# A change to a kernel

A Trainium2 kernel in raw Bass. Each change is traced through the code before it is run; then its result is given, and at the end why.

## The inputs

From the reference program:

~~~python
D_MODEL = 1024
BATCH = 1
SEQ = 1024
DEPTH = 2
DEC_BATCH = 8
DEC_SEQ = 1
PAST_LEN = 1024
PAGE_SIZE = 128
HEAD_DIM = 64
N_HEADS_EVEN = D_MODEL // HEAD_DIM
HEADS_A = N_HEADS_EVEN // 2
HEADS_B = N_HEADS_EVEN - HEADS_A
D_A = HEADS_A * HEAD_DIM
D_B = HEADS_B * HEAD_DIM
D_MIX_EVEN = D_A + D_B
P_EVEN = 3 * D_A + HEADS_A + 3 * D_B
SCALE = HEAD_DIM ** -0.5
ROPE_DIM = HEAD_DIM // 4
ROPE_THETA = 500000.0
Q_BLOCK = 128
DILATIONS = (1, 4, 16)
DIL_BAND = 128
WIN_MAX = DIL_BAND * max(DILATIONS)
CHUNK = 128
D_C = D_MODEL
C_GROUPS = 8
C_GROUP_DIM = D_C // C_GROUPS
D_FF = -(-8 * D_MODEL // (3 * 256)) * 256
N_EVEN = (DEPTH + 1) // 2
N_ODD = DEPTH // 2
NORM_EPS = 1e-6
kernel_name = 'fox_dilated_gmlp_hybrid_step'
~~~

The reference program's inputs, by name, type and shape:

~~~text
x_prompt: float32 [1, 1024, 1024]
x_sample: float32 [8, 1, 1024]
cache_a_k: float32 [1, 80, 128, 8, 64]
cache_a_v: float32 [1, 80, 128, 8, 64]
cache_a_logf: float32 [1, 80, 128, 8]
state_b_k: float32 [1, 8, 1024, 8, 64]
state_b_v: float32 [1, 8, 1024, 8, 64]
page_table: int32 [8, 8]
norm_mix: float32 [2, 1024]
norm_ffn: float32 [2, 1024]
w_in_even: float32 [1, 1024, 3080]
b_forget: float32 [1, 8]
g_q_a: float32 [1, 64]
g_k_a: float32 [1, 64]
g_q_b: float32 [1, 64]
g_k_b: float32 [1, 64]
w_out_even: float32 [1, 1024, 1024]
w_in_c: float32 [1, 1024, 2048]
g_v_c: float32 [1, 1024]
b_v_c: float32 [1, 1024]
w_spatial: float32 [1, 8, 128, 128]
b_spatial: float32 [1, 8, 128]
w_out_c: float32 [1, 1024, 1024]
w_gate_up: float32 [2, 1024, 5632]
w_down: float32 [2, 2816, 1024]
~~~

## The kernel

This version passes the check below. Parts that the changes do not touch are left out, as marked.

~~~python
from contextlib import ExitStack
import concourse.bass as bass
from concourse import mybir
ALU = mybir.AluOpType
ACT = mybir.ActivationFunctionType
AX = mybir.AxisListType.X
F32 = mybir.dt.float32
F32R = mybir.dt.float32r
I32 = mybir.dt.int32
RMAX = bass.bass_isa.ReduceOp.max
P = 128
D = 1024
KT = D // P
SEQ = 1024
NS = 8
T = NS + SEQ
TT = 1 + SEQ // P
HEADS = 8
HD = 64
DH = HEADS * HD
FF = 2816
FT = FF // P
GF = 2
STEPS = FT // GF
PAGES = 8
N_PHYS = 80
EPS = 1e-6
SCALE = HD ** -0.5
NEG = -1e30
BLOCKS = [(0, NS + 3 * P), (NS + 3 * P, 3 * P), (NS + 6 * P, 2 * P)]
NB = len(BLOCKS)
RAW = 2
SPL = 6
# ... lines 34 to 39 stand in the diff
    return NS if tt == 0 else P
def positive_wait(eng, sem, value):
    if not isinstance(value, int) or value > 0:
        eng.wait_ge(sem, value)
class Counted:
    def __init__(self, sem, start):
        self.sem, self.start = sem, start
# ... lines 47 to 52 stand in the diff
        body(i)
def build(nc, a):
    with ExitStack() as ctx:
        used = [nc.sbuf_base]
        ctx.enter_context(nc.sbuf_tensor("arena", [P, (nc.sbuf_usable_end - nc.sbuf_base) // 4 - 16], F32))
        def place(name, shape, dt=F32):
            n = 1
            for s in shape[1:]:
                n *= s
            off = (used[0] + 31) // 32 * 32
            used[0] = off + 4 * n
            assert used[0] <= nc.sbuf_usable_end, (name, used[0], nc.sbuf_usable_end)
            return nc.alloc_sbuf_tensor_at(name, shape, dt, offset=off)
        def sem(name):
            return ctx.enter_context(nc.semaphore(name))
        def sems(name, n):
            return [sem(f"{name}{j}") for j in range(n)]
        ident = place("ident", [P, P])
        ones = place("ones", [P, P])
        tri = place("tri", [P, P])
        gains = place("gains", [P, 4, KT])
        gv = place("gv", [P, KT])
        bv = place("bv", [P, KT])
# ... lines 76 to 81 stand in the diff
        Xh = place("Xh", [P, KT, T], F32R)
        Xl = place("Xl", [P, KT, T], F32R)
        overlay = used[0]
        raw = [place(f"raw{j}", [P, 1024]) for j in range(RAW)]
        Wh = [place(f"Wh{j}", [P, 1024], F32R) for j in range(SPL)]
        Wl = [place(f"Wl{j}", [P, 1024], F32R) for j in range(SPL)]
        stage_memory = used[0]
        BW = BLOCKS[0][1]
        sq = [place(f"sq{j}", [P, BW]) for j in range(2)]
        acc_sq = [place(f"acc_sq{j}", [P, BW]) for j in range(NB)]
        root = [place(f"root{j}", [P, BW]) for j in range(2)]
# ... lines 93 to 95 left out
        NX = 4
        xs_memory = used[0]
        xs = [place(f"xs{j}", [P, D]) for j in range(NX)]
        NZ = 3
# ... lines 100 to 106 left out
        gqk = place("gqk", [P, 4, HD])
        cs = place("cs", [P, 2, TT, 32])
# ... lines 109 to 114 stand in the diff
        sg = place("sg", [P, NB, BLOCKS[0][1]])
        hf = place("hf", [P, NB, BLOCKS[0][1]])
        used[0] = stage_memory
        VM = place("VM", [P, SEQ // P, D])
# ... lines 119 to 125 left out
        b00 = place("b00", [P, KT])
        vsT = place("vsT", [P, KT, NS])
# ... lines 128 to 144 stand in the diff
        lsum = [place(f"lsum{j}", [P, 16]) for j in range(2)]
        rl = place("rl", [P, 16])
# ... lines 147 to 154 stand in the diff
        oS = place("oS", [P, KT, NS])
        used[0] = lfp_memory
        Lb = place("Lb", [P, LOG, HEADS])
        Lm = place("Lm", [P, 2, HEADS])
        LM = place("LM", [P, 2, HEADS])
        Lp = place("Lp", [P, LOG, HEADS])
        dl = place("dl", [P, 2, HEADS])
        drl = place("drl", [P, 2, HEADS])
# ... lines 163 to 172 stand in the diff
        q_prompt = nc.dram_tensor("q_prompt", (2, SEQ, DH), F32).ap()
        q_sample = nc.dram_tensor("q_sample", (2, NS, DH), F32).ap()
        c_dram = nc.dram_tensor("c_dram", (HEADS, SEQ), F32).ap()
        qkv_prompt = [q_prompt, a["k_prompt"], a["v_prompt"]]
        qkv_sample = [q_sample, a["k_sample"], a["v_sample"]]
        const_in = sem("const_in")
        eps_set = sem("eps_set")
        x_in = sems("x_in", NX)
        xt_lo, xt_hi = sem("xt_lo"), sem("xt_hi")
        xt_act, xt_dve = sem("xt_act"), sem("xt_dve")
        raw_in = sems("raw_in", RAW)
        split_high, split_done, w_used = sem("split_high"), sem("split_done"), sem("w_used")
        zero_set = sem("zero_set")
        GU = 2 * NB * GF
        HB = NB * GF
        DN = NB * KT
# ... lines 189 to 201 stand in the diff
            if shape:
                dst = dst.rearrange("p (a b) -> p a b", a=shape)
            with nc.allow_non_contiguous_dma("512-byte and longer runs"):
                return sp.dma_start(dst, src).then_inc(raw_in[slot % RAW], 16)
        def rows(w, k0, nk, c0, nc_):
            return w[k0 * P:(k0 + nk) * P, c0:c0 + nc_].rearrange("(k p) n -> p k n", p=P)
# ... lines 208 to 213 left out
        def load_ffn(sp, base, layer):
            gu, down = a["w_gate_up"][layer], a["w_down"][layer]
            def step(i):
                for t in range(GF):
                    f = i * GF + t
                    for half in range(2):
                        n = 2 * t + half
                        src = gu[:, bass.ds(f * P + half * FF, P)].rearrange("(k p) n -> p k n", p=P)
# ... lines 222 to 232 left out
        def ffn_released(eng, f, i, j):
            if j < 2 * GF:
                f["gu_ps"].wait(eng, i * GU + NB * (j + 1))
            else:
                f["dn_ps"].wait(eng, i * DN + DN)
        def split_unit(pool, n, slot, released):
            h, l, r = Wh[slot % SPL], Wl[slot % SPL], raw[slot % RAW]
            released()
            pool.wait_ge(raw_in[slot % RAW], raw_value(n, slot))
            pool.tensor_tensor(h[:, :], r[:, :], zeros[:, :].to_broadcast([P, 1024]), ALU.add).then_inc(split_high, 1)
            pool.wait_ge(split_high, n + 1)
            pool.tensor_tensor(l[:, :], r[:, :], h[:, :].bitcast(F32), ALU.subtract).then_inc(split_done, 1)
        def raw_value(n, slot):
            return (n - slot % RAW) * (16 // RAW) + 16
        def wh(n):
            return Wh[n % SPL]
        def wl(n):
            return Wl[n % SPL]
# ... lines 251 to 257 stand in the diff
        def norm_square(act, s, t, b, m):
            c0, n = BLOCKS[b]
            s["summed"].wait(act, t - 1)
            act.activation(sq[t % 2][:, 0:n], xT[:, m, c0:c0 + n], ACT.Square).then_inc(s["squared"].sem, 1)
        def norm_add(pool, s, t, b, first):
            n = BLOCKS[b][1]
            s["squared"].wait(pool, t + 1)
            s["summed"].wait(pool, t)
            other = zeros[:, :].to_broadcast([P, n]) if first else acc_sq[b][:, 0:n]
            pool.tensor_tensor(acc_sq[b][:, 0:n], sq[t % 2][:, 0:n], other, ALU.add).then_inc(s["summed"].sem, 1)
        def norm_total(pe, s, b, summed):
            n = BLOCKS[b][1]
            s["summed"].wait(pe, summed)
            s["root"].wait(pe, b - 1)
            nc.tensor.matmul(ps[:, 6 + b % 2, 0:n], ones[:, :], acc_sq[b][:, 0:n], start=True,
# ... lines 273 to 279 stand in the diff
        def norm_rstd(dve, s, b):
            n = BLOCKS[b][1]
            s["root"].wait(dve, b + 1)
            dve.reciprocal(acc_sq[b][:, 0:n], root[b % 2][:, 0:n]).then_inc(s["rstd"].sem, 1)
            s["rstd"].wait(dve, b + 1)
        def norm_scale(dve, s, g, b, m):
            c0, n = BLOCKS[b]
            u = KT * b + m
            s["low_dve" if m % 2 == 0 else "low_pool"].wait(dve, (u - NH) // 2 + 1)
            dve.scalar_tensor_tensor(hs[u % NH][:, 0:n], xT[:, m, c0:c0 + n], gains[:, g, m:m + 1], acc_sq[b][:, 0:n],
                                     ALU.mult, ALU.mult).then_inc(s["scaled"].sem, 1)
        def norm_high(act, s, b, m):
            c0, n = BLOCKS[b]
            u = KT * b + m
            s["scaled"].wait(act, u + 1)
            act.activation(Xh[:, m, c0:c0 + n], hs[u % NH][:, 0:n], ACT.Copy).then_inc(s["high"].sem, 1)
        def norm_low(eng, s, b, m):
            c0, n = BLOCKS[b]
            u = KT * b + m
            s["high"].wait(eng, u + 1)
            eng.tensor_tensor(Xl[:, m, c0:c0 + n], hs[u % NH][:, 0:n], Xh[:, m, c0:c0 + n].bitcast(F32),
                              ALU.subtract).then_inc(s["low_dve" if m % 2 == 0 else "low_pool"].sem, 1)
# ... lines 302 to 310 left out
        def norm_apply_act(act, s, b, between=None):
            for m in range(KT):
                if between:
                    between(m)
                norm_high(act, s, b, m)
        def norm_apply_pool(pool, s, b):
            for m in range(1, KT, 2):
                norm_low(pool, s, b, m)
        def chain(out, pairs, last=None):
            for j, (w, x) in enumerate(pairs):
                ins = nc.tensor.matmul(out, w, x, start=(j == 0), stop=(j == len(pairs) - 1))
            return ins
        def split_products(w_high, w_low, x_high, x_low):
            return [(w_high, x_high), (w_high, x_low), (w_low, x_high)]
        def unit_products(n, c0, w):
            return [pr for k in range(KT)
                    for pr in split_products(Wh[n % SPL][:, k * P:(k + 1) * P], Wl[n % SPL][:, k * P:(k + 1) * P],
                                             Xh[:, k, c0:c0 + w], Xl[:, k, c0:c0 + w])]
        z_ps, z_free, z_squared, z_sum, z_root, z_rs, z_scaled, z_gain, z_rope1, z_done = (
            sem(n) for n in ("z_ps", "z_free", "z_squared", "z_sum", "z_root", "z_rs", "z_scaled", "z_gain", "z_rope1", "z_done"))
        z_out = sems("z_out", NZ)
# ... lines 332 to 338 stand in the diff
                if tt == 0 and k % 2 == 0:
                    pe.wait_ge(split_done, n0 + k // 2 + 1)
                h = Wh[(s0 + k // 2) % SPL][:, (k % 2) * DH:(k % 2 + 1) * DH]
                l = Wl[(s0 + k // 2) % SPL][:, (k % 2) * DH:(k % 2 + 1) * DH]
                xh, xl = Xh[:, k, t0:t0 + P], Xl[:, k, t0:t0 + P]
                nc.tensor.matmul(out, xh, h, start=(k == 0), stop=False)
                nc.tensor.matmul(out, xh, l, start=False, stop=False)
                last = nc.tensor.matmul(out, xl, h, start=False, stop=(k == KT - 1))
# ... lines 347 to 377 stand in the diff
            act.wait_ge(z_done, i * NZT + q + 1)
            act.dma_start(dst, zt[q % NZ][0:r, :]).then_inc(z_out[q % NZ], 16)
        def in_act(act):
            def step(i):
                for c in range(3):
                    for tt in range(TT):
                        q, r = c * TT + tt, token_rows(tt)
                        if c < 2:
                            n = i * 2 * TT + q
                            act.wait_ge(z_ps, i * NZT + q + 1)
# ... lines 388 to 391 left out
                        if c < 2:
                            act.wait_ge(z_sum, n + 1)
# ... lines 394 to 405 stand in the diff
                        p3 = ps[0:r, q % ZB, :].rearrange("p (h e) -> p h e", h=HEADS)
                        if c == 2:
                            positive_wait(dve, z_out[q % NZ], (i * (NZT // NZ) + q // NZ) * 16)
                            dve.wait_ge(z_ps, i * NZT + q + 1)
                            dve.tensor_scalar(z[0:r, :], ps[0:r, q % ZB, :], 1.0, None, ALU.mult).then_inc(z_free, 1)
                            dve.wait_ge(z_free, i * NZT + q + 1)
                            dve.tensor_scalar(ss[0:1, 0:1], z[0:1, 0:1], 1.0, None, ALU.mult).then_inc(z_done, 1)
# ... lines 413 to 415 left out
                        dve.tensor_reduce(ss[0:r, :], zsq[q % 2][0:r, :].rearrange("p (h e) -> p h e", h=HEADS), AX,
                                          ALU.add).then_inc(z_sum, 1)
# ... lines 418 to 424 left out
                        dve.tensor_tensor(z3, z3, gqk[0:r, bass.ds(2 * i + c, 1), :].to_broadcast([r, HEADS, HD]),
                                          ALU.mult).then_inc(z_gain, 1)
# ... lines 427 to 432 left out
                        dve.tensor_tensor(rope_w[0:r, :, 8:16], z3[:, :, 0:8], S2_, ALU.mult).then_inc(z_rope1, 1)
                        dve.wait_ge(z_rope1, n + 1)
                        dve.tensor_tensor(z3[:, :, 0:16], rope_u[0:r], rope_w[0:r], ALU.add).then_inc(z_done, 1)
            peeled_loop(dve, 2, step)
        lg, lg_a = sem("lg"), sem("lg_a")
        lf_out, c_ps, c_out, c_in = sem("lf_out"), sem("c_ps"), sem("c_out"), sem("c_in")
        att_const_in, page_in, lfp_in, db_ps, db = sem("att_const_in"), sem("page_in"), sem("lfp_in"), sem("db_ps"), sem("db")
# ... lines 440 to 465 stand in the diff
            dve.wait_ge(db_ps, 1)
            inner = ps[:, 2, :].rearrange("p (s g h) -> p s g h", s=NS, g=PAGES)
            total = ps[:, 3, :].rearrange("p (s g h) -> p s g h", s=NS, g=PAGES)
            n = done(dve.tensor_scalar(acc[0][:, :, :], ps[:, 4, 0:NS * HEADS].rearrange("p (s h) -> p s h", s=NS),
                                       1.0, None, ALU.mult))
            for j, g in enumerate(reversed(range(PAGES))):
                dve.wait_ge(lg, n)
                dve.tensor_tensor(dbias[:, :, g, :], inner[:, :, g, :], acc[j % 2][:, :, :], ALU.add)
                n = done(dve.tensor_tensor(acc[(j + 1) % 2][:, :, :], total[:, :, g, :], acc[j % 2][:, :, :], ALU.add))
            dve.wait_ge(lg, n)
        def forget_act(act):
            act.wait_ge(lg, 2)
            act.activation(lf_t[2][:, :, :], lf_t[1][:, :, :], ACT.Exp, scale=-1.0).then_inc(lg_a, 1)
# ... lines 479 to 502 stand in the diff
            with nc.allow_non_contiguous_dma("eight values a token"):
# ... lines 504 to 533 stand in the diff
        NSTEP = 16 * PAIRS
# ... lines 535 to 540 left out
        def att_sp(sp):
            for it in range(PAIRS):
                grp, j = it // 4, it % 4
# ... lines 544 to 552 stand in the diff
                    positive_wait(sp, pv_ps, 16 * (it - 1) + 12)
                    sp.dma_start(vp[:, 4:8, :], v_src[:, 4:8, :]).then_inc(v_in2, 16)
                    positive_wait(sp, pv_ps, 16 * it)
                    sp.dma_start(vp[:, 0:4, :], v_src[:, 0:4, :]).then_inc(v_in, 16)
# ... lines 557 to 562 stand in the diff
                    for kind in range(2):
                        cache = a["cache_a_k"] if kind == 0 else a["cache_a_v"]
                        state = a["state_b_k"] if kind == 0 else a["state_b_v"]
                        for slot in range(SLOTS):
                            if kind == 0:
                                positive_wait(sp, dpv_ps, it)
                            else:
                                sp.wait_ge(prod_done, LOG * it + slot + 1 + (slot >= PAGES))
                            if slot < PAGES:
                                page = sp.value_load(pt[0:1, it * PAGES + slot:it * PAGES + slot + 1], min_val=0, max_val=N_PHYS - 1)
                                src = cache[0, bass.ds(page, 1)].rearrange("o t h e -> t (o h e)")
                                sp.dma_start(ring[:, slot, :], src).then_inc(ring_in[slot], 16)
                            else:
                                dil = 4 ** (slot - PAGES)
                                r = min(P, PAGES * P // dil)
                                t0 = PAGES * P - r * dil
                                src = state[0, it, t0:PAGES * P, :, :].rearrange("(r d) h e -> r d (h e)", d=dil)[:, 0, :]
# ... lines 580 to 752 left out
        def att_dve(dve):
# ... lines 754 to 793 left out
            def sample_out(it):
# ... lines 795 to 803 left out
                step(dve.tensor_tensor(do1[:, :, :, :], mine, drl[:, :, :].unsqueeze(2).to_broadcast([P, 2, 4, HEADS]), ALU.mult))
                dve.wait_ge(dch, n + 9)
                step(dve.tensor_tensor(do2[:, :, :, :], do1[:, :, :, :], hsel[:, :, :].unsqueeze(1).to_broadcast([P, 2, 4, HEADS]), ALU.mult))
# ... lines 807 to 812 stand in the diff
                n = P * (qt + 1)
                if it // 4 == 0:
                    b = bias[hh]
# ... lines 816 to 819 left out
                    dve.tensor_tensor(d, d, causal[:, :], ALU.add).then_inc(masked, 1)
# ... lines 821 to 826 stand in the diff
                dve.tensor_tensor_reduce(S2[s % 2][:, 0:n], s_banks(s)[:, 0:n], row, -SCALE, -NEG, ALU.add, ALU.min,
                                         accum_out=mx[:, k:k + 1]).then_inc(s_biased, 1)
                if k == 15 and it < PAIRS - 1:
# ... lines 830 to 852 left out
        ATT_DONE = (osamp, PAIRS + 2)
# ... lines 854 to 1008 left out
        def split_ahead(pool, n):
            if n < UNITS:
                split_unit(pool, n, n, (lambda: wait_released(pool, n - SPL)) if n >= SPL else (lambda: None))
        names = ("g_in g_in2 g_in3 wt_ps wt_done rt_ps rt_done v_ps v_gelu v_sqsum v_stat v_norm mix_ps mix_done vst_ps vst_done "
                 "vs_ps vs_done u_ps u_gelu y_done yh yl cv_out")
        G = {n: sem(n) for n in names.split()}
# ... lines 1015 to 1023 left out
        def gmlp_pe(pe, norm):
# ... lines 1025 to 1036 left out
            for c in range(2):
                for tt in range(TT):
                    q = c * TT + tt
# ... lines 1040 to 1046 stand in the diff
                n = BASE_U + m
                pe.wait_ge(split_done, n + 1)
                for b, (c0, w) in enumerate(BLOCKS):
# ... lines 1050 to 1057 left out
                pe.sem_inc(w_used, 1)
# ... lines 1059 to 1079 left out
        def gmlp_act(act, norm):
# ... lines 1081 to 1086 left out
            for c in range(2):
                for tt in range(TT):
                    q, r = c * TT + tt, token_rows(tt)
                    dst = vs[:, c * DH:(c + 1) * DH] if tt == 0 else VM[:, tt - 1, c * DH:(c + 1) * DH]
# ... lines 1091 to 1093 left out
            for tt in range(TT):
                r = token_rows(tt)
                src = vs[:, :] if tt == 0 else VM[:, tt - 1, :]
# ... lines 1097 to 1120 left out
        def gmlp_dve(dve, norm):
# ... lines 1122 to 1162 left out
            for m in range(KT):
                for b, (c0, w) in enumerate(BLOCKS):
                    j = NB * m + b
                    t0, t1 = (0, 3, 6, 8)[b:b + 2]
# ... lines 1167 to 1172 left out
            for b, (c0, w) in enumerate(BLOCKS):
                for m in range(KT):
                    t0, t1 = (0, 3, 6, 8)[b:b + 2]
                    lo = NS + t0 * P
# ... lines 1177 to 1191 left out
        n1 = NORMS
# ... lines 1193 to 1195 left out
        def _(sp):
            for tt in range(NX):
                src = a["x_sample"] if tt == 0 else a["x_prompt"][(tt - 1) * P:tt * P, :]
                sp.dma_start(xs[tt][0:token_rows(tt), :], src).then_inc(x_in[tt], 16)
            with nc.allow_non_contiguous_dma("small constants, once"):
                for dst, src in ((ident[:, :], a["c_ident"]), (tri[:, :], a["c_uo"][:, 0:P]),
# ... lines 1202 to 1209 left out
                                 (gqk[:, 1, :], a["g_k_a"][0].partition_broadcast(P)),
                                 (gqk[:, 2, :], a["g_q_b"][0].partition_broadcast(P)),
# ... lines 1212 to 1217 stand in the diff
                sp.dma_start(xs[tt % NX][:, :], a["x_prompt"][(tt - 1) * P:tt * P, :]).then_inc(x_in[tt % NX], 16)
# ... lines 1219 to 1233 stand in the diff
            gmlp_sp(sp)
            load_wide(sp, BASE_V + 4, a["w_in_c"][0], D + DH)
            load_narrow(sp, BASE_U, a["w_in_c"][0], 8)
# ... lines 1237 to 1244 left out
        @block.gpsimd
        def _(pool):
# ... lines 1247 to 1270 stand in the diff
            for n in range(BASE_V + SPL, BASE_OC + SPL):
                split_ahead(pool, n)
            residual_pool(pool, BASE_OC, n1[3], lambda n: split_ahead(pool, n))
            ffn_pool(pool, FFN[1], BASE_F1, None)
        def input_ready(eng, b):
            n = (4, 7, 9)[b]
            eng.wait_ge(xt_act, n)
            eng.wait_ge(xt_dve, n)
        @block.tensor
# ... lines 1280 to 1296 stand in the diff
            att_pe(pe)
            pe.wait_ge(*ATT_DONE)
            narrow_pe(pe, BASE_OUT, op_ps, op_free, n1[1])
            ffn_pe(pe, FFN[0], BASE_F0, n1[1], n1[2])
# ... lines 1301 to 1304 left out
            FFN[1]["dn_add"].wait(pe, DN * STEPS)
            for tt in range(TT):
                t0 = token_columns(tt)
                for half, (done, free) in enumerate(((fin_lo, fin_act), (fin_hi, fin_dve))):
                    positive_wait(pe, free, tt - 2)
# ... lines 1310 to 1312 left out
        def finish_half(eng, half):
            done, free = ((fin_lo, fin_act), (fin_hi, fin_dve))[half]
            for tt in range(TT):
                r = token_rows(tt)
                eng.wait_ge(done, tt + 1)
                positive_wait(eng, y_out[tt % 2], 16 * (tt // 2))
                dst, src = yt[tt % 2][0:r, half * 512:(half + 1) * 512], ps[0:r, 3 * half + tt % 3, :]
                if half == 0:
                    eng.activation(dst, src, ACT.Copy).then_inc(free, 1)
# ... lines 1322 to 1324 left out
                    eng.dma_start(out, yt[tt % 2][0:r, :]).then_inc(y_out[tt % 2], 16)
                else:
# ... lines 1327 to 1351 stand in the diff
            ffn_act(act, FFN[0], n1[2])
            gmlp_act(act, n1[2])
            residual_act(act, oc_free, n1[3])
# ... lines 1355 to 1357 left out
        def _(dve):
            dve.memset(eps[:, :], EPS).then_inc(eps_set, 1)
            for tt in range(TT):
                r, t0 = token_rows(tt), token_columns(tt)
                dve.wait_ge(xt_hi, tt + 1)
                dve.tensor_copy(xT[:, 4:8, t0:t0 + r], ps[:, 3 + tt % 3, :].rearrange("p (m t) -> p m t", m=4)[:, :, 0:r]).then_inc(xt_dve, 1)
# ... lines 1364 to 1375 left out
def shape_constants():
# ... lines 1377 to 1379 left out
    tri = (r <= c).astype(f)
    dist = SEQ - P + np.arange(P)[:, None] - np.arange(SEQ)[None, :]
    times = sum(((dist >= 0) & (dist % dil == 0) & (dist <= P * dil)).astype(int) for dil in (1, 4, 16))
    dist_bias = np.where(times > 0, np.log(np.maximum(times, 1)) / SCALE, NEG).astype(f)
    causal = np.where(c <= r, 0.0, NEG).astype(f)
# ... lines 1385 to 1387 left out
    for tt in range(TT):
# ... lines 1389 to 1397 left out
    hsel = np.zeros((P, 4, HEADS), f)
    for ch in range(4):
        for half in range(2):
# ... lines 1401 to 1430 left out
~~~

## The check

Each version is built for the chip and then run in the instruction-level simulator with its race detector on. The run must end, and the outputs must be finite and agree with the reference within bounds. A version can fail by a data race, a semaphore race, a deadlock, NaN or inf, wrong values, a read of memory that it has not written, or a refusal by the build. The simulator fills memory that was never written with NaN and refuses most reads of bytes that still belong to an earlier tile.

## Change 1, to the kernel above

~~~diff
--- before.py
+++ after.py
@@ -34,6 +34,13 @@
 IN_UNITS = 4
 SLOTS = PAGES + 3
 LOG = SLOTS + 2
+BASE_FG, BASE_IN, BASE_OUT = 0, 1, 25
+BASE_F0 = BASE_OUT + 8
+BASE_V = BASE_F0 + 6 * STEPS
+BASE_U = BASE_V + 8
+BASE_OC = BASE_U + 8
+BASE_F1 = BASE_OC + 8
+UNITS = BASE_F1 + 6 * STEPS
 def token_columns(tt):
     return 0 if tt == 0 else NS + (tt - 1) * P
 def token_rows(tt):
@@ -47,6 +54,8 @@
     def wait(self, eng, value):
         if not isinstance(value, int) or value > 0:
             eng.wait_ge(self.sem, value + self.start)
+def is_first(i):
+    return isinstance(i, int) and i == 0
 def peeled_loop(eng, count, body):
     body(0)
     with eng.Fori(1, count) as i:
@@ -76,6 +85,7 @@
         pt = place("pt", [1, NS * PAGES], I32)
         lfp_memory = used[0]
         lfp = place("lfp", [P, NS * PAGES, HEADS])
+        lft = place("lft", [P, TT, HEADS])
         eps = place("eps", [P, 1])
         zeros = place("zeros", [P, 1])
         xT = place("xT", [P, KT, T])
@@ -109,6 +119,8 @@
         bf = place("bf", [P, HEADS])
         used[0] = xs_memory
         fT = place("fT", [HEADS, T])
+        cneg = place("cneg", [HEADS, SEQ])
+        lf_t = [place(f"lf_t{j}", [P, TT, HEADS]) for j in range(4)]
         used[0] = norm_end
         Hh = place("Hh", [P, GF, T], F32R)
         Hl = place("Hl", [P, GF, T], F32R)
@@ -128,17 +140,19 @@
         msT = place("msT", [P, KT, NS])
         vs2 = vs
         used[0] = overlay
-        lft = place("lft", [P, TT, HEADS])
+        assert BASE_OUT % RAW == 1 and BASE_OUT % SPL == 1
         qp = place("qp", [P, 8, P])
         kp = place("kp", [P, 8, P])
         vp = place("vp", [P, 8, P])
+        bias = [place(f"bias{j}", [P, SEQ]) for j in range(2)]
         QT = place("QT", [P, SEQ])
+        dist = place("dist", [P, SEQ])
+        S2 = [place(f"S2{j}", [P, SEQ]) for j in range(2)]
+        qrep = place("qrep", [P, 2, DH])
+        prod = [place(f"prod{j}", [P, DH]) for j in range(2)]
         KTr = place("KTr", [P, SEQ])
-        bias = [place(f"bias{j}", [P, SEQ]) for j in range(2)]
-        dist = place("dist", [P, SEQ])
         causal = place("causal", [P, P])
         score_memory = used[0]
-        S2 = [place(f"S2{j}", [P, SEQ]) for j in range(2)]
         Pr = [place(f"Pr{j}", [P, SEQ]) for j in range(2)]
         PT = [place(f"PT{j}", [P, 8, P]) for j in range(2)]
         mx = place("mx", [P, 16])
@@ -147,8 +161,6 @@
         O = [place(f"O{j}", [P, 8, P]) for j in range(2)]
         ring = place("ring", [P, SLOTS, DH])
         own = place("own", [NS, 4, DH])
-        qrep = place("qrep", [P, 2, DH])
-        prod = [place(f"prod{j}", [P, DH]) for j in range(2)]
         dbias = place("dbias", [P, NS, LOG, HEADS])
         L = place("L", [P, LOG, HEADS])
         hsel = place("hsel", [P, 4, HEADS])
@@ -163,10 +175,7 @@
         do1 = place("do1", [P, 2, 4, HEADS])
         do2 = place("do2", [P, 2, 4, HEADS])
         used[0] = score_memory
-        UO = place("UO", [P, SEQ])
-        cneg = place("cneg", [HEADS, SEQ])
         ustr = place("ustr", [P, P])
-        lf_t = [place(f"lf_t{j}", [P, TT, HEADS]) for j in range(4)]
         lnd = place("lnd", [NS, NS, HEADS])
         acc = [place(f"acc{j}", [P, NS, HEADS]) for j in range(2)]
         ps = ctx.enter_context(nc.psum_tensor("ps", [P, 8, 512], F32))
@@ -189,13 +198,6 @@
         ffn_sem = {k: (sem(f"ffn_{k}"), n * STEPS) for k, n in (
             ("gu_ps", GU), ("silu", HB), ("hid", HB), ("high", HB), ("low", HB), ("dn_ps", DN), ("dn_add", DN))}
         FFN = [{k: Counted(x, n * j) for k, (x, n) in ffn_sem.items()} for j in range(2)]
-        BASE_IN, BASE_FG, BASE_OUT = 0, 24, 25
-        BASE_F0 = BASE_OUT + 8
-        BASE_V = BASE_F0 + 6 * STEPS
-        BASE_U = BASE_V + 8
-        BASE_OC = BASE_U + 8
-        BASE_F1 = BASE_OC + 8
-        UNITS = BASE_F1 + 6 * STEPS
         def load_unit(sp, n, slot, src, shape):
             positive_wait(sp, split_done, n - RAW + 1)
             dst = raw[slot % RAW][:, :]
@@ -251,7 +253,7 @@
         norm_sem = {k: (sem(f"norm_{k}"), n) for k, n in (
             ("squared", NB * KT), ("summed", NB * KT), ("total", NB), ("root", NB), ("rstd", NB),
             ("scaled", NB * KT), ("high", NB * KT), ("low_dve", NB * KT // 2), ("low_pool", NB * KT // 2))}
-        NORMS = [{k: Counted(x, n * j) for k, (x, n) in norm_sem.items()} for j in range(4)]
+        NORMS = [{k: Counted(x, n * (j - (k == "total"))) for k, (x, n) in norm_sem.items()} for j in range(4)]
         def norm_ready(eng, s, b):
             s["low_dve"].wait(eng, KT // 2 * (b + 1))
             s["low_pool"].wait(eng, KT // 2 * (b + 1))
@@ -273,7 +275,10 @@
                              stop=True).then_inc(s["total"].sem, 1)
         def norm_root(act, s, b):
             n = BLOCKS[b][1]
-            s["total"].wait(act, b + 1)
+            if s is NORMS[0]:
+                s["summed"].wait(act, KT * (b + 1))
+            else:
+                s["total"].wait(act, b + 1)
             s["rstd"].wait(act, b - 1)
             act.activation(root[b % 2][:, 0:n], ps[:, 6 + b % 2, 0:n], ACT.Sqrt, bias=eps[:, 0:1],
                            scale=1.0 / D).then_inc(s["root"].sem, 1)
@@ -332,7 +337,7 @@
         bf_in, f_ps, f_out, ft_ps = sem("bf_in"), sem("f_ps"), sem("f_out"), sem("ft_ps")
         ZB = 3
         NZT = 3 * TT
-        def wide_products(pe, n0, s0, w_base, c, tt, q, x_ready):
+        def wide_products(pe, n0, s0, tt, q):
             t0 = token_columns(tt)
             out = ps[:, q % ZB, :]
             for k in range(KT):
@@ -347,31 +352,45 @@
                 if tt == TT - 1 and k % 2 == 1 and k < KT - 1:
                     last.then_inc(w_used, 1)
             return last
-        wd_ps = {}
+        def forget_products(pe, b):
+            c0, w = BLOCKS[b]
+            if b == 0:
+                pe.wait_ge(split_done, BASE_FG + 1)
+            chain(ps[:, 3 + b, 0:w], unit_products(BASE_FG, c0, w)).then_inc(f_ps, 1)
+            if b == NB - 1:
+                pe.wait_ge(f_ps, NB)
+                pe.sem_inc(w_used, 1)
         def in_pe(pe):
             def step(i):
                 for c in range(3):
                     for tt in range(TT):
                         q = c * TT + tt
-                        if isinstance(i, int) and c == 0 and tt in (0, 4, 7):
-                            norm_ready(pe, NORMS[0], (tt >= 4) + (tt >= 7))
+                        if is_first(i) and c == 0 and tt in (0, 4, 7):
+                            b = (tt >= 4) + (tt >= 7)
+                            norm_ready(pe, NORMS[0], b)
+                            forget_products(pe, b)
                         positive_wait(pe, z_free, i * NZT + q - ZB + 1)
-                        last = wide_products(pe, i * 12 + 4 * c, 4 * c, None, c, tt, q, None)
+                        last = wide_products(pe, BASE_IN + i * 12 + 4 * c, BASE_IN + 4 * c, tt, q)
                         last.then_inc(z_ps, 1)
                     pe.wait_ge(z_ps, i * NZT + (c + 1) * TT)
                     pe.sem_inc(w_used, 1)
+                    if is_first(i) and c == 0:
+                        forget_transpose(pe)
+                    if is_first(i) and c == 1:
+                        forget_sums(pe)
             peeled_loop(pe, 2, step)
-            pe.wait_ge(split_done, BASE_FG + 1)
-            for b, (c0, w) in enumerate(BLOCKS):
-                last = chain(ps[:, 3 + b, 0:w], unit_products(BASE_FG, c0, w))
-                last.then_inc(f_ps, 1)
-            pe.wait_ge(f_ps, NB)
-            pe.sem_inc(w_used, 1)
+        def forget_transpose(pe):
             pe.wait_ge(f_out, NB)
             for tt in range(TT):
                 t0 = token_columns(tt)
                 last = nc.tensor.transpose(ps[:, 6, tt * HEADS:(tt + 1) * HEADS], fT[:, t0:t0 + P], ident[0:HEADS, 0:HEADS])
             last.then_inc(ft_ps, 1)
+        def forget_sums(pe):
+            pe.wait_ge(lg, 3)
+            for u in range(SEQ // P):
+                last = chain(ps[0:HEADS, 3 + u // 4, (u % 4) * P:(u % 4 + 1) * P],
+                             [(lft[:, t + 1, :], tri[:, :] if t == u else ones[:, :]) for t in range(u + 1)])
+            last.then_inc(c_ps, 1)
         def in_store(act, i, c, tt, q):
             r = token_rows(tt)
             dst = qkv_sample[c][i] if tt == 0 else qkv_prompt[c][i, (tt - 1) * P:tt * P, :]
@@ -394,12 +413,20 @@
                             positive_wait(act, z_rs, n)
                             act.activation(zstd[0:r, :], ss[0:r, :], ACT.Sqrt, bias=eps[0:r, 0:1],
                                            scale=1.0 / HD).then_inc(z_root, 1)
+                    if is_first(i) and c == 0:
+                        forget_act(act)
                 in_store(act, i, 2, TT - 1, NZT - 1)
             peeled_loop(act, 2, step)
         def in_dve(dve):
             def step(i):
                 for c in range(3):
+                    if is_first(i) and c == 1:
+                        forget_logs(dve)
+                    if is_first(i) and c == 2:
+                        forget_sums_out(dve)
                     for tt in range(TT):
+                        if is_first(i) and c == 0 and tt in (3, 6, 8):
+                            forget_copy(dve, (3, 6, 8).index(tt))
                         q, r = c * TT + tt, token_rows(tt)
                         z, n = zt[q % NZ], i * 2 * TT + q
                         z3 = z[0:r, :].rearrange("p (h e) -> p h e", h=HEADS)
@@ -440,26 +467,31 @@
         q_in, k_in, v_in, own_in, qrep_in = sem("q_in"), sem("k_in"), sem("v_in"), sem("own_in"), sem("qrep_in")
         bias_in = sems("bias_in", 2)
         ring_in = sems("ring_in", SLOTS)
+        def forget_copy(dve, b):
+            c0, w = BLOCKS[b]
+            dve.wait_ge(f_ps, b + 1)
+            dve.tensor_copy(fT[:, c0:c0 + w], ps[0:HEADS, 3 + b, 0:w]).then_inc(f_out, 1)
+        def forget_logs(dve):
+            dve.wait_ge(bf_in, 16)
+            dve.wait_ge(ft_ps, 1)
+            z = ps[:, 6, 0:TT * HEADS].rearrange("p (t h) -> p t h", t=TT)
+            dve.tensor_tensor(lf_t[0][:, :, :], z, bf[:, :].unsqueeze(1).to_broadcast([P, TT, HEADS]), ALU.add).then_inc(lg, 1)
+            dve.wait_ge(lg, 1)
+            dve.scalar_tensor_tensor(lf_t[1][:, :, :], lf_t[0][:, :, :], -1.0, lf_t[0][:, :, :], ALU.mult, ALU.max).then_inc(lg, 1)
+            dve.wait_ge(lg_a, 2)
+            dve.scalar_tensor_tensor(lft[:, :, :], lf_t[0][:, :, :], 0.0, lf_t[3][:, :, :], ALU.min, ALU.subtract).then_inc(lg, 1)
+        def forget_sums_out(dve):
+            dve.wait_ge(c_ps, 1)
+            dve.tensor_scalar(cneg[:, :], ps[0:HEADS, 3:5, :].rearrange("p a b -> p (a b)"), -1.0 / SCALE, None,
+                              ALU.mult).then_inc(lg, 1)
         def forget_dve(dve):
-            count = [0]
+            count = [4]
             def done(ins):
                 count[0] += 1
                 ins.then_inc(lg, 1)
                 return count[0]
-            for b, (c0, w) in enumerate(BLOCKS):
-                dve.wait_ge(f_ps, b + 1)
-                dve.tensor_copy(fT[:, c0:c0 + w], ps[0:HEADS, 3 + b, 0:w]).then_inc(f_out, 1)
-            dve.wait_ge(bf_in, 16)
-            dve.wait_ge(ft_ps, 1)
-            z = ps[:, 6, 0:TT * HEADS].rearrange("p (t h) -> p t h", t=TT)
-            n = done(dve.tensor_tensor(lf_t[0][:, :, :], z, bf[:, :].unsqueeze(1).to_broadcast([P, TT, HEADS]), ALU.add))
-            dve.wait_ge(lg, n)
-            n = done(dve.scalar_tensor_tensor(lf_t[1][:, :, :], lf_t[0][:, :, :], -1.0, lf_t[0][:, :, :], ALU.mult, ALU.max))
-            dve.wait_ge(lg_a, 2)
-            n = done(dve.scalar_tensor_tensor(lft[:, :, :], lf_t[0][:, :, :], 0.0, lf_t[3][:, :, :], ALU.min, ALU.subtract))
-            dve.wait_ge(c_ps, 1)
-            n = done(dve.tensor_scalar(cneg[:, :], ps[0:HEADS, 0:2, :].rearrange("p a b -> p (a b)"), -1.0 / SCALE, None, ALU.mult))
-            dve.wait_ge(att_const_in, ATT_CONSTS * 16)
+            dve.wait_ge(z_ps, 2 * NZT)
+            dve.tensor_tensor(ustr[:, :], ones[:, :], tri[:, :], ALU.subtract)
             n = done(dve.tensor_tensor(lnd[:, :, :], lft[0:NS, 0, :].unsqueeze(1).to_broadcast([NS, NS, HEADS]),
                                        ident[0:NS, 0:NS].unsqueeze(2).to_broadcast([NS, NS, HEADS]), ALU.mult))
             dve.memset(L[:, :, :], 0.0)
@@ -479,24 +511,15 @@
             act.wait_ge(lg_a, 1)
             act.activation(lf_t[3][:, :, :], lf_t[2][:, :, :], ACT.Ln, bias=1.0).then_inc(lg_a, 1)
         def forget_pe(pe):
-            pe.wait_ge(lg, 3)
-            pe.wait_ge(att_const_in, ATT_CONSTS * 16)
-            for half in range(2):
-                lo, hi = half * 512, (half + 1) * 512
-                tiles = [t for t in range(8) if t * P < hi]
-                for t in tiles:
-                    c0 = max(lo, t * P)
-                    last = nc.tensor.matmul(ps[0:HEADS, half, c0 - lo:512], lft[:, t + 1, :],
-                                            UO[:, c0 - t * P:hi - t * P], start=(t == 0), stop=(t == tiles[-1]))
-            last.then_inc(c_ps, 1)
             pe.wait_ge(lfp_in, 16 * NS * PAGES)
+            pe.wait_ge(lg, 5)
+            pe.wait_ge(z_free, 2 * NZT)
             flat = lfp[:, :, :].rearrange("p g h -> p (g h)")
             nc.tensor.matmul(ps[:, 2, :], ustr[:, :], flat, start=True, stop=True)
             nc.tensor.matmul(ps[:, 3, :], ones[:, :], flat, start=True, stop=True)
-            pe.wait_ge(lg, 5)
             nc.tensor.matmul(ps[:, 4, 0:NS * HEADS], ones[0:NS, :], lnd[:, :, :].rearrange("p s h -> p (s h)"),
                              start=True, stop=True).then_inc(db_ps, 1)
-        ATT_CONSTS = 6
+        ATT_CONSTS = 3
         def pages_sp(sp):
             sp.dma_start(pt[:, :], a["page_table"].rearrange("s g -> (s g)").rearrange("(o n) -> o n", o=1)).then_inc(page_in, 16)
             sp.wait_ge(page_in, 16)
@@ -504,30 +527,39 @@
                 with sp.Fori(0, NS * PAGES) as g:
                     page = sp.value_load(pt[0:1, bass.ds(g, 1)], min_val=0, max_val=N_PHYS - 1)
                     sp.dma_start(lfp[:, bass.ds(g, 1), :], a["cache_a_logf"][0, bass.ds(page, 1)].rearrange("o t h -> t o h")).then_inc(lfp_in, 16)
-        def forget_sp(sp):
-            sp.wait_ge(ft_ps, 1)
-            for j in range(NZ):
-                sp.wait_ge(z_out[j], 16 * 2 * NZT // NZ)
-            for dst, src in ((UO, "c_uo"), (ustr, "c_ustrict"), (dist, "c_dist"), (causal, "c_causal"), (hsel, "c_hsel")):
-                sp.dma_start(dst[...] if False else dst[:], a[src]).then_inc(att_const_in, 16)
-            sp.dma_start(dbias[:, :, SLOTS - 3:LOG, :], a["c_dbias"]).then_inc(att_const_in, 16)
-            with nc.allow_non_contiguous_dma("rows of a head group"):
-                for j, src in enumerate((a["k_sample"][0], a["v_sample"][0], a["k_sample"][1], a["v_sample"][1])):
-                    sp.dma_start(own[:, j, :], src).then_inc(own_in, 16)
+        def forget_store(sp):
             sp.wait_ge(lg, 3)
             with nc.allow_non_contiguous_dma("eight values a token"):
                 sp.dma_start(a["logf_prompt"].rearrange("(t p) h -> p t h", p=P), lft[:, 1:TT, :]).then_inc(lf_out, 16)
                 sp.dma_start(a["logf_sample"], lft[0:NS, 0, :]).then_inc(lf_out, 16)
             sp.wait_ge(lg, 4)
             sp.dma_start(c_dram, cneg[:, :]).then_inc(c_out, 16)
+        def load_qk(sp, it):
+            grp, cols = it // 4, slice(it % 4 * P, (it % 4 + 1) * P)
+            with nc.allow_non_contiguous_dma("512-byte runs"):
+                sp.dma_start(qp[:, :, :], q_prompt[grp, :, cols].rearrange("(t p) e -> p t e", p=P)).then_inc(q_in, 16)
+                sp.dma_start(kp[:, :, :], a["k_prompt"][grp, :, cols].rearrange("(t p) e -> p t e", p=P)).then_inc(k_in, 16)
+        def att_begin_sp(sp):
+            sp.wait_ge(z_ps, 2 * NZT)
+            for j in range(NZ):
+                sp.wait_ge(z_out[j], 16 * 2 * NZT // NZ)
+            load_qk(sp, 0)
+            for dst, src in ((causal, "c_causal"), (hsel, "c_hsel")):
+                sp.dma_start(dst[:], a[src]).then_inc(att_const_in, 16)
+            sp.dma_start(dbias[:, :, SLOTS - 3:LOG, :], a["c_dbias"]).then_inc(att_const_in, 16)
             sp.wait_ge(c_out, 16)
+        def att_later_sp(sp):
+            sp.dma_start(dist[:], a["c_dist"]).then_inc(dist_in, 16)
+            with nc.allow_non_contiguous_dma("rows of a head group"):
+                for j, src in enumerate((a["k_sample"][0], a["v_sample"][0], a["k_sample"][1], a["v_sample"][1])):
+                    sp.dma_start(own[:, j, :], src).then_inc(own_in, 16)
         s_ps, s_biased, p_done, pt_ps, pt_out, pv_ps, o_out, o_norm, rl_done = (
             sem(n) for n in ("s_ps", "s_biased", "p_done", "pt_ps", "pt_out", "pv_ps", "o_out", "o_norm", "rl_done"))
         qk_ps, qk_act, qk_dve, masked, ot_ps, ot_high, ot_low = (
             sem(n) for n in ("qk_ps", "qk_act", "qk_dve", "masked", "ot_ps", "ot_high", "ot_low"))
         prod_done, log_done, dch, ar_done, dp_done, dsum_ps, dpv_ps, osamp = (
             sem(n) for n in ("prod_done", "log_done", "dch", "ar_done", "dp_done", "dsum_ps", "dpv_ps", "osamp"))
-        v_in2 = sem("v_in2")
+        v_in2, dist_in = sem("v_in2"), sem("dist_in")
         PAIRS = 8
         HSTEPS = 8
         STEP = [(hh, qt) for hh in range(2) for qt in reversed(range(HSTEPS))]
@@ -544,9 +576,9 @@
                 cols = slice(j * P, (j + 1) * P)
                 v_src = a["v_prompt"][grp, :, cols].rearrange("(t p) e -> p t e", p=P)
                 with nc.allow_non_contiguous_dma("512-byte runs"):
-                    positive_wait(sp, qk_ps, 4 * it)
-                    sp.dma_start(qp[:, :, :], q_prompt[grp, :, cols].rearrange("(t p) e -> p t e", p=P)).then_inc(q_in, 16)
-                    sp.dma_start(kp[:, :, :], a["k_prompt"][grp, :, cols].rearrange("(t p) e -> p t e", p=P)).then_inc(k_in, 16)
+                    if it:
+                        sp.wait_ge(qk_ps, 4 * it)
+                        load_qk(sp, it)
                     if grp == 0:
                         positive_wait(sp, s_biased, 16 * (it - 1) + 8)
                         sp.dma_start(bias[0][:, :], c_dram[2 * j, :].partition_broadcast(P)).then_inc(bias_in[0], 16)
@@ -557,6 +589,8 @@
                     if grp == 0:
                         positive_wait(sp, s_biased, 16 * it)
                         sp.dma_start(bias[1][:, :], c_dram[2 * j + 1, :].partition_broadcast(P)).then_inc(bias_in[1], 16)
+                    if it == 0:
+                        att_later_sp(sp)
                     positive_wait(sp, prod_done, LOG * it)
                     for g in range(2):
                         sp.dma_start(qrep[:, g, :], q_sample[g, it, :].partition_broadcast(P)).then_inc(qrep_in, 16)
@@ -807,6 +841,7 @@
                 dve.wait_ge(dch, n + 10)
                 dve.tensor_reduce(oS[:, :, it], do2[:, :, :, :].rearrange("p g c h -> p (g c) h"), AX, ALU.add).then_inc(osamp, 1)
             copy_keys(0)
+            dve.wait_ge(att_const_in, 16 * ATT_CONSTS)
             for s in range(NSTEP):
                 it, k = divmod(s, 16)
                 hh, qt = STEP[k]
@@ -821,6 +856,8 @@
                     dve.wait_ge(masked, s + 1)
                     row = b[:, 0:n]
                 else:
+                    if it == PAIRS // 2 and k == 0:
+                        dve.wait_ge(dist_in, 16)
                     row = dist[:, SEQ - n:SEQ]
                 dve.wait_ge(s_ps, s + 1)
                 positive_wait(dve, p_done, s - 1)
@@ -1040,7 +1077,7 @@
                     if c == 0 and tt in (0, 4, 7):
                         norm_ready(pe, norm, (tt >= 4) + (tt >= 7))
                     positive_wait(pe, G["v_gelu"], q - ZB + 1)
-                    wide_products(pe, BASE_V + 4 * c, BASE_V + 4 * c, None, c, tt, q, None).then_inc(G["v_ps"], 1)
+                    wide_products(pe, BASE_V + 4 * c, BASE_V + 4 * c, tt, q).then_inc(G["v_ps"], 1)
                 pe.wait_ge(G["v_ps"], (c + 1) * TT)
                 pe.sem_inc(w_used, 1)
             def u_unit(m):
@@ -1212,6 +1249,7 @@
                                  (gqk[:, 3, :], a["g_k_b"][0].partition_broadcast(P))):
                     sp.dma_start(dst, src).then_inc(const_in, 16)
                 sp.dma_start(bf[:, :], a["b_forget"][0].partition_broadcast(P)).then_inc(bf_in, 16)
+            load_unit(sp, BASE_FG, BASE_FG, rows(a["w_in_even"], 0, KT, 3 * DH, P), KT)
             for tt in range(NX, TT):
                 sp.wait_ge(xt_lo, tt - NX + 1)
                 sp.wait_ge(xt_hi, tt - NX + 1)
@@ -1219,15 +1257,17 @@
             def project(i):
                 for c in range(3):
                     for j in range(IN_UNITS):
-                        n = 4 * c + j
+                        n = BASE_IN + 4 * c + j
                         src = a["w_in_even"][2 * j * P:(2 * j + 2) * P, bass.ds(i * (3 * DH + HEADS) + c * DH, DH)]
-                        load_unit(sp, BASE_IN + i * 12 + n, n, src.rearrange("(k p) n -> p k n", p=P), 2)
-            peeled_loop(sp, 2, project)
-            load_unit(sp, BASE_FG, BASE_FG, rows(a["w_in_even"], 0, KT, 3 * DH, P), KT)
+                        load_unit(sp, i * 12 + n, n, src.rearrange("(k p) n -> p k n", p=P), 2)
+            project(0)
             pages_sp(sp)
-            forget_sp(sp)
+            forget_store(sp)
+            with sp.Fori(1, 2) as i:
+                project(i)
+            att_begin_sp(sp)
             att_sp(sp)
-            sp.wait_ge(*ATT_DONE)
+            sp.wait_ge(qk_ps, 4 * PAIRS)
             load_narrow(sp, BASE_OUT, a["w_out_even"][0], 8)
             load_ffn(sp, BASE_F0, 0)
             load_wide(sp, BASE_V, a["w_in_c"][0], D)
@@ -1247,24 +1287,25 @@
             pool.memset(zeros[:, :], 0.0).then_inc(zero_set, 1)
             pool.memset(ones[:, :], 1.0).then_inc(zero_set, 1)
             pool.wait_ge(zero_set, 2)
-            for t in range(NB * KT):
-                b = t // KT
-                norm_add(pool, n1[0], t, b, t % KT == 0)
-                if t < SPL:
-                    split_ahead(pool, t)
-                if b > 0 and t % 2 == 1:
-                    norm_low(pool, n1[0], b - 1, t % KT)
-            norm_apply_pool(pool, n1[0], NB - 1)
+            for b in range(NB):
+                for n in range((0, 3, 5, 6)[b], (0, 3, 5, 6)[b + 1]):
+                    split_ahead(pool, n)
+                norm_apply_pool(pool, n1[0], b)
             def project(i):
-                for n in range(12):
-                    if not isinstance(i, int) or i > 0 or n >= SPL:
+                for j in range(12):
+                    n = BASE_IN + j
+                    if not is_first(i) or n >= SPL:
                         split_unit(pool, i * 12 + n, n, lambda: positive_wait(pool, w_used, i * 12 + n - SPL + 1))
             peeled_loop(pool, 2, project)
-            split_ahead(pool, BASE_FG)
             att_pool(pool)
+            pool.wait_ge(log_done, LOG * PAIRS)
+            split_ahead(pool, BASE_OUT)
+            split_ahead(pool, BASE_OUT + 1)
+            pool.wait_ge(s_ps, NSTEP)
+            split_ahead(pool, BASE_OUT + 2)
             pool.wait_ge(*ATT_DONE)
             pool.wait_ge(dpv_ps, PAIRS)
-            for n in range(BASE_OUT, BASE_OUT + SPL):
+            for n in range(BASE_OUT + 3, BASE_OUT + SPL):
                 split_ahead(pool, n)
             residual_pool(pool, BASE_OUT, n1[1], lambda n: split_ahead(pool, n))
             ffn_pool(pool, FFN[0], BASE_F0, n1[2])
@@ -1280,17 +1321,25 @@
         def _(pe):
             pe.wait_ge(const_in, 16 * CONSTS)
             pe.wait_ge(zero_set, 2)
-            for tt in range(TT):
-                r = token_rows(tt)
-                pe.wait_ge(x_in[tt % NX], 16 * (tt // NX + 1))
-                for half, (done, free) in enumerate(((xt_lo, xt_act), (xt_hi, xt_dve))):
-                    positive_wait(pe, free, tt - 2)
-                    for m in range(4):
-                        last = nc.tensor.transpose(ps[:, 3 * half + tt % 3, m * P:m * P + r],
-                                                   xs[tt % NX][0:r, (4 * half + m) * P:(4 * half + m + 1) * P], ident[0:r, 0:r])
-                    last.then_inc(done, 1)
             for b in range(NB):
-                norm_total(pe, n1[0], b, KT * (b + 1))
+                for tt in range((0, 4, 7)[b], (4, 7, 9)[b]):
+                    r = token_rows(tt)
+                    pe.wait_ge(x_in[tt % NX], 16 * (tt // NX + 1))
+                    for half, (done, free) in enumerate(((xt_lo, xt_act), (xt_hi, xt_dve))):
+                        positive_wait(pe, free, tt - 2)
+                        for m in range(4):
+                            last = nc.tensor.transpose(ps[:, 3 * half + tt % 3, m * P:m * P + r],
+                                                       xs[tt % NX][0:r, (4 * half + m) * P:(4 * half + m + 1) * P], ident[0:r, 0:r])
+                        last.then_inc(done, 1)
+                n = BLOCKS[b][1]
+                n1[0]["root"].wait(pe, b - 1)
+                for m in range(KT):
+                    t = KT * b + m
+                    n1[0]["squared"].wait(pe, t + 1)
+                    nc.tensor.matmul(ps[:, 6 + b % 2, 0:n], ones[:, :], sq[t % 2][:, 0:n], start=(m == 0),
+                                     stop=(m == KT - 1)).then_inc(n1[0]["summed"].sem, 1)
+            pe.wait_ge(xt_act, TT)
+            pe.wait_ge(xt_dve, TT)
             in_pe(pe)
             forget_pe(pe)
             pe.wait_ge(lg, 14)
@@ -1327,25 +1376,30 @@
                     eng.tensor_copy(dst, src).then_inc(free, 1)
         @block.scalar
         def _(act):
-            for tt in range(TT):
-                r, t0 = token_rows(tt), token_columns(tt)
-                act.wait_ge(xt_lo, tt + 1)
-                act.activation(xT[:, 0:4, t0:t0 + r], ps[:, tt % 3, :].rearrange("p (m t) -> p m t", m=4)[:, :, 0:r],
-                               ACT.Copy).then_inc(xt_act, 1)
+            def copy_input(tiles):
+                for tt in tiles:
+                    r, t0 = token_rows(tt), token_columns(tt)
+                    act.wait_ge(xt_lo, tt + 1)
+                    act.activation(xT[:, 0:4, t0:t0 + r], ps[:, tt % 3, :].rearrange("p (m t) -> p m t", m=4)[:, :, 0:r],
+                                   ACT.Copy).then_inc(xt_act, 1)
+            def squares(b):
+                input_ready(act, b)
+                for m in range(KT):
+                    norm_square(act, n1[0], KT * b + m, b, m)
+            copy_input(range(0, 4))
+            squares(0)
+            copy_input(range(4, 7))
             act.wait_ge(eps_set, 1)
-            for t in range(NB * KT):
-                b = t // KT
-                if t % KT == 0:
-                    input_ready(act, b)
-                    if b > 0:
-                        norm_root(act, n1[0], b - 1)
-                norm_square(act, n1[0], t, b, t % KT)
-                if b > 0:
-                    norm_high(act, n1[0], b - 1, t % KT)
-            norm_root(act, n1[0], NB - 1)
-            norm_apply_act(act, n1[0], NB - 1)
+            norm_root(act, n1[0], 0)
+            squares(1)
+            copy_input(range(7, TT))
+            norm_apply_act(act, n1[0], 0)
+            norm_root(act, n1[0], 1)
+            squares(2)
+            norm_apply_act(act, n1[0], 1)
+            norm_root(act, n1[0], 2)
+            norm_apply_act(act, n1[0], 2)
             in_act(act)
-            forget_act(act)
             act.wait_ge(lg, 14)
             att_act(act)
             residual_act(act, op_free, n1[1])
~~~

### Trace

1. The diff, in order.
 - Unit numbers: `BASE_FG` 24→0, `BASE_IN` 0→1, `BASE_OUT` stays 25.
 - `is_first` is added.
 - `lft` becomes persistent after `lfp`; `cneg` and `lf_t` move to `xs_memory`; the attention layout is reordered; `UO` is gone.
 - `NORMS` "total" starts shift; `norm_root` waits `summed` for norm 0.
 - Forget gate work moves into the projection (banks 3-6; sems `f_ps`, `f_out`, `ft_ps`, `lg`, `c_ps`).
 - `forget_dve`/`forget_pe` wait differently, `ustr` is computed, `ATT_CONSTS` 6→3.
 - The SP order is split into `forget_store`, `att_begin_sp`, `att_later_sp`; `dist_in` is new.
 - Units 25-27 are split during attention.
 - PE sums the squares of norm 0 in banks 6/7, and Scalar is reordered.

2. Units. Unit 0: raw0, slot 0, `raw_value` 16. Unit 1: raw1, (1-1)*8+16=16. Unit 2: 32. In `project`, n runs 1..12 and i*12 keeps n modulo 2 and 6. PE waits `split_done` ≥ 1+12i+4c+k//2+1, and reads slot (1+4c+k//2)%6. Last unit is 24; `BASE_OUT` 25 has 25%2=1, 25%6=1, so the assert holds and later numbers are unchanged.

3. Release order. Does `w_used` 1 mean unit 0? `forget_products(pe, 2)` runs at tt=7, waits `f_ps` 3, then increments; units 1-4 follow at tt=8 (three attached, one `sem_inc`). Pool's unit 6 waits `w_used` ≥ 1, unit 7 ≥ 2; trip i=1 waits 12i+n-5. The order matches.

4. Norm 0. Scalar writes `sq[t%2]` after `summed` ≥ t-1; PE reads after `squared` ≥ t+1 and increments `summed` from the matmul. At t=2 the wait is 1, the finished read of t=0. The root of block b waits 8(b+1), the whole group. PE's block 2 reuses bank 6 after `root` ≥ 1. Total increments: none for norm 0, so starts of norms 1, 2, 3 are 0, 3, 6, matching `n*(j-1)`. `acc_sq[b]` is written by `reciprocal` before scaling reads it.

5. Can the new prologue lock? PE tile 4 needs `xt_act`/`xt_dve` 2, and Scalar copies tiles 0-3 first. PE block 1 sums need `squares(1)`, after `norm_root(0)`, which needs only `summed` 8. Tiles 7 and 8 need `xt_act` 5 and 6, given by `copy_input(range(4, 7))`. Vector then finishes its copies and can scale block 0. Pool's units 1 and 2 need SP past tile 8's load, which waits `xt_lo`/`xt_hi` 5, reached at PE tile 4. Pool then does the low parts. No cycle appears; Vector's own loop over blocks is not printed, but Scalar's root(b)/high(b) order is the former one.

6. Forget products. Banks 3,4,5 last held input transposes; PE waits `xt_dve` TT. Vector copies at tt=3,6,8 waiting `f_ps` 1,2,3, issued by PE at tt=0,4,7. The transpose waits `f_out` 3 and writes bank 6, whose last reader, root 2, precedes `norm_ready` of block 2. `forget_logs` at c=1 needs `ft_ps`; Scalar stops in `forget_act` after c=0 until `lg` 2. Vector's q=8 does not need the deferred store of q=8, so both meet.

7. Cumulative sums. `forget_sums` waits `lg` 3 and writes banks 3,4 in eight successive closed chains per 128 columns. Each start clears flag bits of the bank, not data (Trainium skill, "PSUM — Partial Sum Buffer"), and no chain is left open. For u=2: ones over tiles 0 and 1, `tri` (r<=c) over tile 2, the inclusive sum. `forget_sums_out` waits `c_ps` and takes `lg` to 4. `count = [4]` makes `lnd` 5, so `lg` 14 still holds.

8. SP. `forget_store` stands between project(0) and project(1). `lg` 4 needs c=0 and c=1 of trip 0, units 1-8, already issued. No cycle. `lft` is no longer overlaid, so its store reads stable bytes. `c_out` is awaited before `att_sp`, hence before `ring` can cover `cneg`.

9. Bytes from `xs_memory`: `fT` 4128, `cneg` 4096, `lf_t` 4*288, about 9.4 KB, inside `xs` (16384), whose last transposes PE has finished. From `lfp_memory`: 416+64+64+416+64+64+256+256=1600 ≤ 2048, so `lft` is clear. Attention shrinks by the 288 B that the persistent part gains; other stages grow 288 B.

10. Attention offsets from `overlay`: qp raw0, kp raw1, vp Wh0, bias Wh1/Wh2, QT Wh3, dist Wh4, S2 Wh5/Wl0, qrep Wl1, prod Wl2, KTr Wl3, causal at 49152 in Wl4, score memory 49664. `ustr`, `lnd`, `acc` lie in Wl4. Vector writes `ustr` after `z_ps` 54, the end of all weight reads.

11. Lost wait: `forget_dve` used to follow SP's `z_out` waits. Do its writes hit `zt` under a store? By the printed sizes, Pr ends 57856, PT 66048, O near 74.5K, ring near 97.0K, own near 105.2K, then dbias and L. `zt` follows `xs`, starting near 68.3K plus the `hs` buffers plus 16.4K, and spans 6 KB; with four `hs` buffers it ends near 97.1K. dbias and L lie beyond. Exact `hs` count is not printed. Tables or `cs` under dbias are read by Vector itself earlier, and Vector has waited for those reads (`z_rope1` for `cs`). DMA-written parts come after the `z_out` waits.

12. `forget_pe`: bank 2 waits `z_free` 54, banks 3,4 wait `lg` 5, past `cneg`'s read. `ustr = ones - tri` is r>c, the strict matrix. Its write precedes `lnd`, which carries `lg` 5; the Vector queue is strict FIFO (Trainium skill, "PSUM — Partial Sum Buffer").

13. Constants. Vector waits `att_const_in` 48 before step 0: causal, hsel and c_dbias are three DMAs. `dist` is first read at pair 4, behind `dist_in` 16. The reader of dbias stands in unprinted lines.

14. Early output units. 25 writes Wh1 (bias0, done after pair 3) and Wl1 (qrep); 26 Wh2 and Wl2 (prod): both behind `log_done` 104. 27 writes QT and KTr behind `s_ps` 128. 28-30 touch dist, S2, Pr, vp and wait `ATT_DONE`. Raw loads over qp/kp wait `qk_ps` 32. The increments of `log_done` are not printed, though 13 logs a pair matches `prod_done`.

15. Weighing: every traced cycle opens and every alias has a wait. The riskiest new access is unit 25/26 over bias, qrep and prod, closed by `pool.wait_ge(log_done, LOG * PAIRS)`; second is Vector's early dbias/L write. The forecast is a pass, with residual doubt over unprinted readers.

Verdict before the run: it passes the check (chance of passing: 80 in 100).

### Result

The version passed the check.

## Why change 1 passed

A near version failed with a data race:

~~~text
RaceCondition: Single-core race (core 0)
WRITE(Wh0_65) without proper synchronization with prior op READ(Wh0_65) which is PE instruction #863, but this WRITE is only synchronized with PE instructions through #861.
Prior Instruction I-4828 :  PE Matmult out=[dt.float32@ps_set+1536:[[4096, 128], [1, 392]]] in=[dt.float32r@Xl_62_set:[[8256, 128], [1, 392]], dt.float32r@Wh0_65_set:[[1024, 128], [1, 128]]] start_tensor_calc=False stop_tensor_calc=False tile_size=(128, 128) tile_position=(0, 0) 
[cut]
~~~

From that version to this one (the hunks that bear on the fault; 4 others are left out):

~~~diff
--- before.py
+++ after.py
@@ -55,4 +55,6 @@
         if not isinstance(value, int) or value > 0:
             eng.wait_ge(self.sem, value + self.start)
+def is_first(i):
+    return isinstance(i, int) and i == 0
 def peeled_loop(eng, count, body):
     body(0)
@@ -364,5 +366,5 @@
                     for tt in range(TT):
                         q = c * TT + tt
-                        if isinstance(i, int) and c == 0 and tt in (0, 4, 7):
+                        if is_first(i) and c == 0 and tt in (0, 4, 7):
                             b = (tt >= 4) + (tt >= 7)
                             norm_ready(pe, NORMS[0], b)
~~~

The easiest place to break is the forget work inside the peeled loop. Slot 0 holds unit 0 only at first; Pool later puts units 6, 12, 18 and 24 there, so `forget_products` may run only in trip 0. `is_first(i)`, that is `isinstance(i, int) and i == 0`, keeps it there.

The near version tested only `isinstance(i, int)`. Its message names a PE matmul into byte 1536*4 of `ps`, bank 3, 392 columns, reading `Xl` and `Wh0`: the second product of `forget_products(pe, 0)`. PE matmuls and transposes before trip 1 count 72 + 24 + 72 + 648 + 9 + 36 = 861. So #863 is the second matmul of a repeated call, and the index of `eng.Fori(1, 2)` evidently passed as an int there. The unordered write is likely Pool's unit 18: it waits `w_used` ≥ 13, which trip 0 supplies (1 + 12), so it is ordered only through #861.

The rule: a slot's release count must cover every read of the slot. It comes from the code's `w_used` scheme and the race message. In the kernel before the change the same `isinstance` test guarded only `norm_ready`, whose repeated wait is already met and harmless.

On a chip. No chip run of this version is shown, and a pass in the simulator leaves that open.

The trace in hindsight. The forecast was right. Step 3 came nearest: it recounts `w_used` correctly, but takes one call of `forget_products` for granted, and step 1 says only "`is_first` is added". No step asks what type the index of `Fori(1, 2)` has, which is the point the near version failed on. The recounted totals hold: 9376 bytes behind "about 9.4 KB", 1600 of 2048, `log_done` 104, `z_ps` 54. Step 11 rests on a guessed count of `hs` buffers, step 13 on left-out readers of `dbias`, step 14 on left-out increments of `log_done`, and step 5 on Vector's left-out loop. The pass settles these doubts for the simulator only.

To carry over. When one-time work is moved into a peeled loop body, check that its guard tests the index value and not only its type, since a `Fori` of one trip may hand over an int. Then count whether the slot's release covers a repeated read.
